# A change to a kernel

A Trainium2 kernel in Tile. Each change is traced through the code before it is run; then its result is given, and at the end why.

## The reference

~~~python
import numpy as np
def setup_inputs():
    batch, seq_len, in_dim, out_dim = 16, 2048, 256, 256
    rank = 16
    return {
        "x": np.random.randn(batch, seq_len, in_dim).astype(np.float32),
        "W": np.random.randn(in_dim, out_dim).astype(np.float32) * 0.02,
        "lora_A": np.random.randn(in_dim, rank).astype(np.float32) * 0.02,
        "lora_B": np.random.randn(rank, out_dim).astype(np.float32) * 0.02,
        "lora_E": np.random.randn(rank).astype(np.float32),
        "scale": np.float32(1.0),
    }
def reference(x: np.ndarray, W: np.ndarray, lora_A: np.ndarray, lora_B: np.ndarray,
              lora_E: np.ndarray, scale: float) -> np.ndarray:
    batch, seq_len, in_dim = x.shape
    out_dim = W.shape[1]
    x_flat = x.reshape(-1, in_dim)
    y = x_flat @ W
    lora_out = x_flat @ lora_A
    lora_out = lora_out * lora_E
    lora_out = lora_out @ lora_B
    y = y + scale * lora_out
    return y.reshape(batch, seq_len, out_dim).astype(np.float32)
import numpy as _np_drawn
_drawn = setup_inputs
def setup_inputs():
    _np_drawn.random.seed(8457646)
    return _drawn()
~~~

## The kernel

This version passes the check below.

~~~python
import concourse.bass as bass
import concourse.tile as tile
from concourse import mybir
PLAN = [48, 32, 48, 32, 48, 48]
PIECES = {0: [16, 32], 2: [24, 24]}
SLOTS = [48, 48, 48, 32]
LEAD = 4
AFTER = {1: [4, 5]}
HOLD = 14, 1
ISSUE_LOAD, ISSUE_STORE = {5: 17}, {}
S, G = 8, 4
P = 128
FP32 = mybir.dt.float32
BF16 = mybir.dt.bfloat16
class Count:
    def __init__(self, nc, name):
        self.sem = nc.alloc_semaphore(name)
        self.total = 0
    def by(self, ins, n=1):
        self.total += n
        ins.then_inc(self.sem, n)
        return self.total
def kernel_body(tc, x, W, lora_A, lora_B, lora_E, scale, out):
    nc = tc.nc
    x_flat = x.flatten_outer_dims()
    out_flat = out.flatten_outer_dims()
    N, K = x_flat.shape
    M = out_flat.shape[1]
    R = lora_B.shape[0]
    KC = K // P
    assert K == M and sum(PLAN) * P == N
    starts = [sum(PLAN[:i]) * P for i in range(len(PLAN))]
    steps = [(i, r) for i, b in enumerate(PLAN) for r in range(0, b, S)]
    NS = len(steps)
    assert NS % 2 == 0
    def rows_of(flat, i):
        b, r0 = PLAN[i], starts[i]
        return flat[r0:r0 + b * P, :].rearrange("(p b) k -> p b k", b=b)
    def sbuf(name, shape, dt):
        return nc.alloc_sbuf_tensor(name, shape, dt).ap()
    def psum(name, shape, dt):
        return nc.alloc_psum_tensor(name, shape, dt).ap()
    slots = [sbuf(f"xy{s}", [P, rows, K], FP32) for s, rows in enumerate(SLOTS)]
    a_sb = sbuf("a_sb", [P, KC, R], FP32)
    e_sb = sbuf("e_sb", [R, 1], FP32)
    w_sb = sbuf("w_sb", [P, KC, M], FP32)
    b_sb = sbuf("b_sb", [R, M], FP32)
    b_bf = sbuf("b_bf", [R, M], BF16)
    ate = sbuf("ate", [R, KC, P], BF16)
    weff = sbuf("weff", [P, KC, M], BF16)
    ident = sbuf("ident", [P, P], FP32)
    xb = [sbuf(f"xb{k}", [P, S, K], BF16) for k in range(2)]
    words = [t[:, :, :].rearrange("p s k -> p (s k)").bitcast(FP32).rearrange("p (s w) -> p s w", s=S) for t in xb]
    xt = [sbuf(f"xt{k}", [P, S, P], FP32) for k in range(2)]
    pairs = [t[:, :, :].rearrange("p s t -> p (s t)").bitcast(BF16).rearrange("p (s t c) -> p s t c", s=S, c=KC) for t in xt]
    ps_xt = [psum(f"psum_xt{k}", [P, S, P], FP32) for k in range(2)]
    ps_y = [psum(f"psum_y{k}", [P, G, M], FP32) for k in range(2)]
    ps_at = ps_xt[1][:R, :KC, :]
    ps_aeb = ps_xt[1][:, S // 2:, :].rearrange("p s t -> p (s t)").rearrange("p (c m) -> p c m", c=KC)
    s_w, s_a, s_b, s_e = (Count(nc, f"s_{k}") for k in "wabe")
    pieces = {}
    for i, b in enumerate(PLAN):
        parts = PIECES.get(i, [b])
        pieces[i] = [(sum(parts[:j]), n) for j, n in enumerate(parts)]
    s_ld = {(i, r): Count(nc, f"s_ld{i}_{r}") for i in pieces for r, n in pieces[i]}
    s_st = [Count(nc, f"s_st{i}") for i in range(len(PLAN))]
    s_id, s_set, s_v, s_t, s_m, s_y = (
        Count(nc, k) for k in ("s_id", "s_set", "s_v", "s_t", "s_m", "s_y"))
    can_m = nc.alloc_semaphore("can_m")
    can_t = [nc.alloc_semaphore(f"can_t{k}") for k in range(2)]
    can_y = [[nc.alloc_semaphore(f"can_y{h}_{k}") for k in range(2)] for h in range(S // G)]
    def slot(i):
        return slots[i % LEAD][:, :PLAN[i], :]
    opening = []
    def transfer(queue, count, **aps):
        ins = queue.dma_start(**aps)
        for names in opening:
            names.add(ins.ins.name)
        count.by(ins, 16)
    def load(i):
        for r, n in pieces[i]:
            transfer(nc.sync, s_ld[i, r], out=slot(i)[:, r:r + n, :], in_=rows_of(x_flat, i)[:, r:r + n, :])
    def store(i):
        transfer(nc.sync, s_st[i], out=rows_of(out_flat, i), in_=slot(i))
    def spent(engine, count):
        engine.wait_ge(count.sem, count.total).then_inc(count.sem, -count.total)
    def take(sem):
        nc.tensor.wait_ge(sem, 1).then_inc(sem, -1)
    opening.append(tc.info.no_tile_sem_insts)
    transfer(nc.sync, s_w, out=w_sb, in_=W.rearrange("(p c) m -> p c m", c=KC))
    transfer(nc.scalar, s_a, out=a_sb, in_=lora_A.rearrange("(p c) r -> p c r", c=KC))
    transfer(nc.scalar, s_b, out=b_sb, in_=lora_B)
    transfer(nc.scalar, s_e, out=e_sb, in_=lora_E[:, None])
    for i in range(LEAD):
        load(i)
    opening.clear()
    tc.close()
    tc.compile()
    s_id.by(nc.gpsimd.memset(ident, 0.0))
    nc.gpsimd.wait_ge(s_id.sem, 1)
    s_id.by(nc.gpsimd.affine_select(
        out=ident, in_=ident, compare_op=mybir.AluOpType.not_equal, fill=1.0, base=0,
        pattern=[[-1, P]], channel_multiplier=1))
    def rounded(t):
        i, r = steps[t]
        if (i, r) in s_ld:
            nc.vector.wait_ge(s_ld[i, r].sem, 16)
        if t == HOLD[0]:
            for _ in range(10):
                nc.vector.engine_nop()
            nc.vector.wait_ge(s_st[HOLD[1]].sem, 16)
        nc.vector.tensor_copy(out=xb[t % 2], in_=slot(i)[:, r:r + S, :]).then_inc(can_t[t % 2], 1)
    def copied(t):
        nc.vector.wait_ge(s_t.sem, t + 1)
        nc.vector.tensor_copy(out=xt[t % 2], in_=ps_xt[t % 2]).then_inc(can_m, 1)
    nc.vector.wait_ge(s_b.sem, 16)
    s_v.by(nc.vector.tensor_copy(out=b_bf, in_=b_sb))
    nc.tensor.wait_ge(s_a.sem, 16)
    nc.tensor.wait_ge(s_id.sem, 2)
    for c in range(KC):
        at_done = nc.tensor.transpose(ps_at[:, c, :], a_sb[:, c, :], ident)
    s_set.by(at_done)
    nc.vector.wait_ge(s_e.sem, 16)
    nc.vector.wait_ge(s_set.sem, 1)
    s_v.by(nc.vector.tensor_scalar(
        out=ate, in0=ps_at, scalar1=e_sb, scalar2=float(scale),
        op0=mybir.AluOpType.mult, op1=mybir.AluOpType.mult))
    nc.tensor.wait_ge(s_v.sem, 2)
    for c in range(KC):
        aeb_done = nc.tensor.matmul(ps_aeb[:, c, :], ate[:, c, :], b_bf, start=True, stop=True)
    s_set.by(aeb_done)
    nc.vector.wait_ge(s_w.sem, 16)
    nc.vector.wait_ge(s_set.sem, 2)
    s_v.by(nc.vector.tensor_add(out=weff, in0=w_sb, in1=ps_aeb))
    rounded(0)
    rounded(1)
    for t in range(NS):
        copied(t)
        if t + 2 < NS:
            rounded(t + 2)
    nc.vector.sem_inc(can_t[NS % 2], 1)
    def transposed(k):
        nc.tensor.wait_ge(can_t[k], 1)
        for j in range(S):
            done = nc.tensor.transpose(ps_xt[k][:, j, :], words[k][:, j, :], ident)
            if j == 1:
                done.then_inc(can_t[k], -1)
        done.then_inc(s_t.sem, 1)
    def multiplied(k):
        take(can_m)
        for h in range(S // G):
            nc.tensor.wait_ge(can_y[h][k], 1)
            for j in range(G):
                for c in range(KC):
                    done = nc.tensor.matmul(
                        ps_y[h][:, j, :], pairs[k][:, h * G + j, :, c], weff[:, c, :],
                        start=(c == 0), stop=(c == KC - 1))
                if j == 0:
                    done.then_inc(can_y[h][k], -1)
            done.then_inc(s_m.sem, 1)
    transposed(0)
    nc.tensor.wait_ge(s_v.sem, 3)
    with nc.tensor.Fori(0, NS // 2):
        for k in range(2):
            transposed(1 - k)
            multiplied(k)
    s_t.total, s_m.total = NS + 1, NS * S // G
    for h in range(S // G):
        nc.scalar.sem_inc(can_y[h][0], 1)
    n = 0
    for i, r in [(i, r + g) for i, r in steps for g in range(0, S, G)]:
        n += 1
        nc.scalar.wait_ge(s_m.sem, n)
        t, h = divmod(n - 1, S // G)
        y = nc.scalar.copy(out=slot(i)[:, r:r + G, :], in_=ps_y[h])
        free = can_y[h][(t + 1) % 2]
        if r + G < PLAN[i]:
            y.then_inc(free, 1)
        else:
            done = s_y.by(y)
            if n < s_m.total:
                nc.scalar.wait_ge(s_y.sem, done)
                nc.scalar.sem_inc(free, 1)
            nc.sync.wait_ge(s_y.sem, done)
            if i in ISSUE_STORE:
                nc.sync.wait_ge(s_t.sem, ISSUE_STORE[i])
            store(i)
            for later in AFTER.get(i, []):
                nc.sync.wait_ge(s_st[later - LEAD].sem, 16)
                if later in ISSUE_LOAD:
                    nc.sync.wait_ge(s_t.sem, ISSUE_LOAD[later])
                load(later)
    for count in [s_a, s_id]:
        spent(nc.tensor, count)
    spent(nc.tensor, s_v)
    for count in [s_b, s_e, s_w, s_set, s_t] + list(s_ld.values()):
        spent(nc.vector, count)
    spent(nc.scalar, s_m)
    nc.tensor.wait_ge(can_y[0][NS % 2], 1).then_inc(can_y[0][NS % 2], -1)
    for count in [s_y] + s_st:
        spent(nc.sync, count)
_INS = ['x', 'W', 'lora_A', 'lora_B', 'lora_E', 'scale']
_OUTS = [((16, 2048, 256), 'float32')]
_NUMBERS = {'scale': 1.0}
def kernel(**inputs):
    import numpy as _np
    import concourse.bacc as _bacc
    import concourse.tile as _tile
    from concourse import mybir as _mybir
    from concourse.bass_utils import run_bass_kernel_spmd as _run
    nc = _bacc.Bacc("TRN2", target_bir_lowering=False, num_devices=1)
    arrays, args = {}, []
    for name in _INS:
        if name in _NUMBERS:
            args.append(_NUMBERS[name])
            continue
        a = _np.ascontiguousarray(inputs[name])
        if a.dtype.kind in "iu":
            a = a.astype(_np.int64)
        arrays[f"in_{name}_dram"] = a
        args.append(nc.dram_tensor(f"in_{name}_dram", a.shape, _mybir.dt.from_np(a.dtype), kind="ExternalInput").ap())
    for i, (shape, dtype) in enumerate(_OUTS):
        dt = _mybir.dt.from_np(_np.dtype(dtype))
        args.append(nc.dram_tensor(f"out_{i}_dram", shape, dt, kind="ExternalOutput").ap())
    with _tile.TileContext(nc) as tc:
        kernel_body(tc, *args)
    r = _run(nc, [arrays], core_ids=[0])
    got = tuple(r.results[0][f"out_{i}_dram"] for i in range(len(_OUTS)))
    return got[0]
~~~

## The check

Each version is built for the chip and then run in the instruction-level simulator with its race detector on. The run must end, and the outputs must be finite and agree with the reference within bounds. A version can fail by a data race, a semaphore race, a deadlock, NaN or inf, wrong values, a read of memory that it has not written, or a refusal by the build. The simulator fills memory that was never written with NaN and refuses most reads of bytes that still belong to an earlier tile. Tile gives a tile its slot at its first write; tiles of one tag take their slots in the order in which the code first writes them, while other ready work may be reordered; a deadlock over slots is found when the kernel is built. The race detector takes semaphore waits and drains, with what follows from them, as order. Queue order serves between TensorE's matmuls and transposes, except in the row-tile case below; on another engine it does not order a compute instruction's write after an earlier compute instruction's read, whatever the distance. It also counts as data races, when nothing orders them, two engines on one PSUM bank and 32-partition quadrant, reads included; two matmuls from different row tiles of one tiling mode into one bank and quadrant; and two Pool instructions in which different Q7 cores both read or both write the same 16 partitions, the cores being counted from each operand's start partition. A wait on an engine's compute instruction covers its earlier compute instructions. Most reads of SBUF or PSUM bytes last written under another tensor's name are refused, padding included.

## Change 1, to the kernel above

~~~diff
--- before.py
+++ after.py
@@ -7,7 +7,7 @@
 LEAD = 4
 AFTER = {1: [4, 5]}
 HOLD = 14, 1
-ISSUE_LOAD, ISSUE_STORE = {5: 17}, {}
+ISSUE_LOAD, ISSUE_STORE = {5: 16}, {3: 26}
 S, G = 8, 4
 P = 128
 FP32 = mybir.dt.float32
@@ -193,11 +193,11 @@
     for count in [s_a, s_id]:
         spent(nc.tensor, count)
     spent(nc.tensor, s_v)
-    for count in [s_b, s_e, s_w, s_set, s_t] + list(s_ld.values()):
+    for count in [s_b, s_e, s_w, s_set] + list(s_ld.values()):
         spent(nc.vector, count)
     spent(nc.scalar, s_m)
     nc.tensor.wait_ge(can_y[0][NS % 2], 1).then_inc(can_y[0][NS % 2], -1)
-    for count in [s_y] + s_st:
+    for count in [s_y, s_t] + s_st:
         spent(nc.sync, count)
 _INS = ['x', 'W', 'lora_A', 'lora_B', 'lora_E', 'scale']
 _OUTS = [((16, 2048, 256), 'float32')]
~~~

### Trace

1. Hunks in order.
   - `ISSUE_LOAD` for tile 5 goes from 17 to 16, a sync-queue wait on `s_t` before `load(5)` (slot 1).
   - `ISSUE_STORE` gains `{3: 26}`, a sync wait on `s_t` before `store(3)` (slot 3).
   - `s_t` leaves the list spent on the vector queue.
   - `s_t` joins the list spent on the sync queue, between `s_y` and `s_st`. No shape, bank or buffer changes.

2. Numbers. PLAN gives 6, 4, 6, 4, 6, 6 steps: tile 0 is steps 0-5, tile 1 is 6-9, tile 2 is 10-15, tile 3 is 16-19, tile 4 is 20-25, tile 5 is 26-31, so NS = 32. `transposed` runs once before the loop, as `transposed(0)`, and 32 times inside it. Each run does `done.then_inc(s_t.sem, 1)`, so the last value is 33 = NS + 1, and the transpose of step t brings `s_t` to t + 1.

3. Can the wait for 16 hang? After tile 1 the sync queue runs `store(1)`, a wait on `s_st[0]`, `load(4)`, a wait on `s_st[1]`, then `s_t >= 16`, then `load(5)`. Value 16 needs the transpose of step 15, in tile 2, whose two pieces were loaded at the opening. On the vector queue `rounded(14)` first waits for `s_st[1]`, and `store(1)` is already issued. `store(2)` sits behind this wait, but neither vector, tensor nor scalar waits for it. The value arrives.

4. Does the lower value free slot 1 too early? `load(5)` writes slot 1, last read by `store(1)`. The line `nc.sync.wait_ge(s_st[later - LEAD].sem, 16)` precedes it and takes the full 16, which the Trainium skill's DMA page requires for landed data. Vector reads of slot 1 in steps 6-9 fed the matmuls behind the scalar copies, whose `s_y` preceded `store(1)`. The protection never came from 17.

5. Can the wait for 26 hang? At `store(3)` sync has passed `s_y >= 4`. Value 26 needs the transpose of step 25, tile 4, row 40. `load(4)` is one piece, issued after `store(1)`, so its data arrives without `store(3)`. The transpose of step 25 comes after the multiply of step 23, which needs `can_y` from scalar. Scalar waits on `s_m` and its own `s_y` only, never on sync. Vector for step 26 waits for `load(5)`, issued before `store(2)`. No cycle forms. Stores 4 and 5 merely queue later.

6. Slot 3 while `store(3)` waits: SLOTS[3] is 32 rows, and tiles 4 and 5 map to slots 0 and 1. No later load names slot 3, so the delayed store reads bytes that scalar finished under `s_y = 4`.

7. Who waits on `s_t`, and is each wait ordered before the clear? Sync's waits for 16 and 26 stand before the clear on the same queue. Vector's waits run from 1 to 32 in `copied(t)`. The final one precedes the copy into `xt[1]`, which increments `can_m`. The last `take(can_m)` needs the 32nd increment, and its matmuls raise `s_m` to 64. Scalar waits `s_m >= 64`, copies and raises `s_y` to 6; sync waits for 6 before `store(5)`. The chain covers every vector wait.

8. Are all increments in before -33? `spent` waits for `s_t.total`, set to 33 after the loop. The 33rd transpose waits for `can_t[0]`, given by `nc.vector.sem_inc(can_t[NS % 2], 1)`. No increment remains. Placement after the `s_y` clear is harmless, since sync already passed `s_y >= 6`.

9. Can different increments meet a wait? Only tensor transposes increment `s_t`, one at a time, and the skill's TensorE page states that matmuls complete in program order. Nothing lowers `s_t` before the end, so 16 and 26 each name one increment.

10. What did the removed vector wait also cover? The vector spends that remain are `s_b`, `s_e`, `s_w`, `s_set` and the loads. Vector itself waited on each of those at its full total, and no other queue waits on them. The extra transpose reads `xb[0]` and writes `ps_xt[0]`, which no vector instruction touches afterwards. Leaving the old clear on vector would have left sync's wait for 26 unordered with it; the move covers that.

11. Weighing. No data order was loosened, both new thresholds are reachable, and the clear has a chain from every waiter. The riskiest new access is sync's -33 on `s_t` against vector's wait for 32, closed by `nc.sync.wait_ge(s_y.sem, done)` for tile 5. The forecast is a pass.

Verdict before the run: it passes the check (chance of passing: 95 in 100).

### Result

The version passed the check. It also gave the right result on a Trainium2 chip.

## Why change 1 passed

A near version failed with a semaphore race:

~~~text
SemaphoreRace: DVE (I-467) decrements semaphore 121:s_t from 33 to 0 and is not ordered after SP (I-405)'s wait for it >= 26, which this update can make false again: on hardware the wait may pass before that, after it, or never.
~~~

From that version to this one:

~~~diff
--- before.py
+++ after.py
@@ -8,5 +8,5 @@
 AFTER = {1: [4, 5]}
 HOLD = 14, 1
-ISSUE_LOAD, ISSUE_STORE = {5: 17}, {3: 26}
+ISSUE_LOAD, ISSUE_STORE = {5: 16}, {3: 26}
 S, G = 8, 4
 P = 128
@@ -194,9 +194,9 @@
         spent(nc.tensor, count)
     spent(nc.tensor, s_v)
-    for count in [s_b, s_e, s_w, s_set, s_t] + list(s_ld.values()):
+    for count in [s_b, s_e, s_w, s_set] + list(s_ld.values()):
         spent(nc.vector, count)
     spent(nc.scalar, s_m)
     nc.tensor.wait_ge(can_y[0][NS % 2], 1).then_inc(can_y[0][NS % 2], -1)
-    for count in [s_y] + s_st:
+    for count in [s_y, s_t] + s_st:
         spent(nc.sync, count)
 _INS = ['x', 'W', 'lora_A', 'lora_B', 'lora_E', 'scale']
~~~

The change could most easily have broken where `s_t` is lowered by 33 while another queue may still be waiting on it. `ISSUE_STORE` `{3: 26}` adds a sync wait before `store(3)`. Nothing on the vector queue waits for that store or for anything sync does after it.

In the near version `s_t` stood in the vector list. The message names exactly that pair: DVE's decrement from 33 to 0 against SP's wait for 26. The deciding rule, from the message, is that a decrement which can make a wait false must be ordered after that wait.

Here `for count in [s_y, s_t] + s_st:` spends it on sync, so both sync waits precede the clear on the same queue. Vector's waits, up to 32, are covered too: the last `copied` raises `can_m`, the last matmuls bring `s_m` to 64, scalar's last copy brings `s_y` to 6, and sync waits for that. The 33 increments are complete because `spent` waits for `s_t.total`.

In the original kernel sync's only `s_t` wait, for 17, preceded `load(5)`, and vector waited for that load before step 26. That ordered the vector clear.

Both thresholds are reachable: step 15 uses data loaded at the opening, and step 25 uses `load(4)`, issued before either wait.

The trace in hindsight. The forecast was right. Step 7 decided it, by following vector's last wait through `can_m`, `s_m` and `s_y` to sync, and step 8 completed it with the full 33 increments. Step 10 also foresaw the near version's failure: a vector clear would have left "sync's wait for 26 unordered with it", the pair the message names. Recounted values agree: 32 steps, 33 transposes, `s_m` 64, `s_y` 6, steps 15 and 25 for thresholds 16 and 26. The result settles the hang doubts of steps 3 and 5. No step rested on left-out lines or a guess.

To carry over. When a wait on a shared semaphore is added to a queue, check that the final decrement is ordered after that wait as well as after the old ones; a wait followed only by a store that the clearing engine never waits for gives no such order.
